# A change to a kernel

A Trainium2 kernel in Tile. Each change is traced through the code before it is run; then its result is given, and at the end why.

## The inputs

From the reference program:

~~~python
D_MODEL = 1024
BATCH = 1
SEQ = 2048
DEPTH = 1
HEAD_DIM = 64
N_HEADS_FOX = D_MODEL // (2 * HEAD_DIM)
N_HEADS_SB = D_MODEL // (2 * HEAD_DIM)
D_FOX = N_HEADS_FOX * HEAD_DIM
D_SB = N_HEADS_SB * HEAD_DIM
D_MIX = D_FOX + D_SB
N_IN = 3 * D_FOX + 3 * D_SB + N_HEADS_FOX
BLOCK_Q = 128
D_FF = int(round(8 * D_MODEL / 3 / 64)) * 64
CONV_WIDTH = 3
N_MOD = 6
EPS = 1e-6
kernel_name = 'hybrid_fox_stickbreaking_convffn_adaln'
_drawn_inputs = setup_inputs
def setup_inputs(seed: int = 0) -> dict:
    key = jax.random.key(seed)
    ks = jax.random.split(key, 16)
    L, D = DEPTH, D_MODEL
    f32 = jnp.float32
    def nrm(k, shape, s):
        return jax.random.normal(k, shape, f32) * s
    return {
        'x': nrm(ks[0], (BATCH, SEQ, D), 1.0),
        'c': nrm(ks[1], (BATCH, D), 1.0),
        'w_ada': nrm(ks[2], (L, D, N_MOD * D), D ** -0.5),
        'b_ada': nrm(ks[3], (L, N_MOD * D), 0.02),
        'g_attn': 1.0 + nrm(ks[4], (L, D), 0.02),
        'w_in': nrm(ks[5], (L, D, N_IN), D ** -0.5),
        'b_fgate': 2.0 + nrm(ks[6], (L, N_HEADS_FOX), 0.5),
        'g_out_fox': 1.0 + nrm(ks[7], (L, D_FOX), 0.02),
        'g_out_sb': 1.0 + nrm(ks[8], (L, D_SB), 0.02),
        'w_out': nrm(ks[9], (L, D_MIX, D), D_MIX ** -0.5),
        'g_mlp': 1.0 + nrm(ks[10], (L, D), 0.02),
        'w_up': nrm(ks[11], (L, D, 2 * D_FF), D ** -0.5),
        'conv_w': nrm(ks[12], (L, CONV_WIDTH, 2 * D_FF), CONV_WIDTH ** -0.5),
        'conv_b': nrm(ks[13], (L, 2 * D_FF), 0.02),
        'w_down': nrm(ks[14], (L, D_FF, D), D_FF ** -0.5),
        'g_final': 1.0 + nrm(ks[15], (D,), 0.02),
    }
def setup_inputs(seed=0):
    import zlib
    import numpy as np
    out = dict(_drawn_inputs(seed))
    spreads = {}
    factors = {'g_attn': 4.805,
     'g_out_fox': 7.924,
     'g_out_sb': 7.462,
     'g_mlp': 4.529,
     'conv_b': 5.551,
     'g_final': 2.85}
    for name, (base, spread) in spreads.items():
        noise = np.random.default_rng([zlib.crc32(name.encode()), seed]).standard_normal(out[name].shape)
        drawn = base * np.exp(spread * noise) if base else spread * noise
        out[name] = __import__('jax').numpy.asarray(drawn.astype(out[name].dtype))
    for name, factor in factors.items():
        out[name] = (out[name] * factor).astype(out[name].dtype)
    return out
~~~

## The kernel

This version passes the check below. Parts that the changes do not touch are left out, as marked.

~~~python
from contextlib import ExitStack, contextmanager, nullcontext
import concourse.bass as bass
import concourse.tile as tile
from concourse import mybir
from concourse._compat import with_exitstack
from concourse.masks import make_identity
F32 = mybir.dt.float32
F32R = mybir.dt.float32r
BF16 = mybir.dt.bfloat16
AF = mybir.ActivationFunctionType
ALU = mybir.AluOpType
PSUM = bass.MemoryType.PSUM
DRAM = bass.MemoryType.DRAM
P = 128
S = 2048
D = 1024
KT = D // P
HD = 64
NH = 8
NPAIR = 8
TB = 512
NTB = S // TB
DFF = 2752
NFULL = DFF // P
REST = DFF - NFULL * P
EPS = 1e-6
BIG = 1e30
@with_exitstack
def kernel_body(ctx: ExitStack, tc: tile.TileContext, x, c, w_ada, b_ada, g_attn, w_in, b_fgate,
# ... lines 30 to 33 left out
    def f(t):
        return t.bitcast(F32)
    def split(hi, lo, src, lo_engine=None):
        nc.scalar.activation(hi, src, AF.Copy)
        (lo_engine or nc.gpsimd).tensor_sub(lo, src, f(hi))
    const = ctx.enter_context(tc.tile_pool(name="const", bufs=1))
    dram = ctx.enter_context(tc.tile_pool(name="dram", bufs=1, space=DRAM))
    hs = [[dram.tile([P, 2, TB], F32, name=f"hs{t}_{k}") for k in range(KT)] for t in range(NTB)]
    os_ = [[dram.tile([P, TB], F32, name=f"os{p}_{t}") for t in range(NTB)] for p in range(NPAIR)]
    hms = [dram.tile([P, KT, 2 * TB], F32, name=f"hm{s}") for s in range(2)]
    gs = [[dram.tile([P if k < NFULL else REST, 2 * TB], F32, name=f"g{k}_{s}") for s in range(2)]
          for k in range(NFULL + 1)]
    wos = [dram.tile([P, 2, D], F32, name=f"wos{k}") for k in range(KT)]
    x1s = [dram.tile([P, D], F32, name=f"x1s{t}") for t in range(S // P)]
# ... lines 48 to 54 left out
    rstd = [dram.tile([2 * NPAIR, TB], F32, name=f"rstd{t}") for t in range(NTB)]
# ... lines 56 to 76 left out
    def rms_scale(pool, xts, tag, junk=None):
# ... lines 78 to 87 left out
        for _ in g:
            pass
    def interleave(main, n, fillers, follow):
        live = [[g, k, 0] for g, k, _ in fillers if g is not None]
        for i, _ in enumerate(main):
            tick()
            follow(i)
            for e in live:
                while e[2] < (i + 1) * e[1] / n:
                    e[2] += 1
                    if next(e[0], StopIteration) is StopIteration:
                        e[2] = 1 << 30
        for g, _, whole in fillers:
            if g is not None and whole:
                drain(g)
    pools = {}
    def open_pool(name, side=None, space=None):
        st = pools[name] = ExitStack()
        kw = dict(space=space) if space is not None else {}
        return st.enter_context(tc.tile_pool(name=name, bufs=1, side=side, reuse_waits="tile", **kw))
# ... lines 108 to 112 left out
    sl_ = open_pool("sl")
# ... lines 114 to 116 left out
    def bank(pool, tag, bufs):
        return pool.tile([P, 512], F32, name=f"ps_{tag}", tag=tag, bufs=bufs)
    pj = lambda: bank(psa, "pj", 2)
    qk = lambda: bank(psb, "qk", 2)
    pt = lambda: bank(psb, "pt", 3)
    pv = lambda: bank(psb, "pv", 1)
    def load_x(tb):
        xts = [px.tile([P, D], F32, name="xt", tag="xt", bufs=4) for _ in range(TB // P)]
        for i, xt in enumerate(xts):
            nc.sync.dma_start(xt, x[tb * TB + i * P:tb * TB + (i + 1) * P, :])
        return xts
# ... lines 128 to 131 left out
    def begin_block(tb):
        blocks.append(load_x(tb))
    def normalize_block(xts):
        junk = f(sb.tile([P, 2, 2 * 2 * P], F32R, name="at", tag="at", bufs=3)).rearrange("p a n -> p (a n)")
        r = rms_scale(px, xts, "a", junk)
        for i, xt in enumerate(xts):
# ... lines 138 to 140 left out
    def load_ada(g):
        for m in range(4):
# ... lines 143 to 149 left out
            elif m < 2:
                w = sb.tile(shape, F32, name="ada", tag="at", bufs=3)
# ... lines 152 to 157 left out
            adas.append(w)
    def load_raw(first, step):
        ws = []
        for m in range(2):
            w = sb.tile([P, 4, 2, P], F32, name="raws", tag="V", bufs=5)
            for k in range(4):
                r = (4 * m + k) * P
                nc.sync.dma_start(w[:, k], w_in[r:r + P, first:first + (step + 1) * P].rearrange(
                    "p (a n) -> p a n", n=P)[:, 0:step + 1:step, :])
# ... lines 167 to 169 left out
    @contextmanager
    def fixed():
        with ExitStack() as order:
            for ins in last.values():
                order.enter_context(tc.issue_after(ins))
            n = len(nc.cur_bb.bb.instructions)
            yield
        for ins in nc.cur_bb.bb.instructions[n:]:
            last[ins.engine] = ins
# ... lines 179 to 181 left out
    with fixed():
# ... lines 183 to 192 left out
    raws = {"qk": next(raw_qk)}
    load_ada(1)
    next(raw_qk)
# ... lines 196 to 198 left out
    raws["v"] = next(raw_v)
    next(raw_v)
# ... lines 201 to 206 left out
    def unpack_rows():
# ... lines 208 to 210 left out
        nc.vector.scalar_tensor_tensor(gba, cols[:, R_BA + KT:R_BA + 2 * KT], 1.0, cols[:, R_GA:R_GA + KT], ALU.add, ALU.mult)
# ... lines 212 to 215 left out
    class mod_cols:
# ... lines 217 to 221 left out
        def add(self, k0, k1):
# ... lines 223 to 225 left out
            for k in range(max(1, k0), k1):
                nc.vector.scalar_tensor_tensor(self.t, self.w[k], cs[:, k:k + 1], self.t, ALU.mult, ALU.add)
        def total(self, *ks):
            for k in ks:
                a, v = (self.t, ones[:, 0:1]) if k is None else (self.w[k], cs[:, k:k + 1])
                b = self.b[:, 4 * len(self.terms):][:, 0:4]
                self.terms.append(k)
                for i in range(4):
                    nc.tensor.matmul(b[:, i:i + 1], a[:, i // 2, i % 2 * P:(i % 2 + 1) * P], v, start=True, stop=True)
        def finish(self):
            g, n = self.g, len(self.terms)
            k2 = slice(2 * g, 2 * g + 2)
            m = sm.tile([P, 4], F32, name="msum", bufs=2)
            nc.vector.tensor_reduce(m, self.b[:, 0:4 * n].rearrange("p (j i) -> p i j", i=4),
                                    mybir.AxisListType.X, ALU.add)
            nc.vector.tensor_add(mod_a[:, 1, k2], m[:, 0:2], cols[:, R_BA + 2 * g:R_BA + 2 * g + 2])
            nc.vector.tensor_mul(m[:, 2:4], m[:, 2:4], cols[:, R_GA + 2 * g:R_GA + 2 * g + 2])
            nc.vector.tensor_add(mod_a[:, 0, k2], m[:, 2:4], gba[:, k2])
    def forget_sums():
# ... lines 245 to 255 left out
        for t in range(NTB):
# ... lines 257 to 259 left out
            nc.vector.tensor_tensor_scan(z, e, e, carry, ALU.add, ALU.bypass)
# ... lines 261 to 263 left out
    def load_w(kind, p):
        base = (0 if kind == "fox" else 3 * 512) + p * P
        def load(tag, kt, first, step):
            if (kind, p) == ("sb", 0):
                raw = raws[tag][kt]
            else:
                raw = sl_.tile([P, 2, P], F32, name=f"raw_{tag}", tag="wraw", bufs=3)
                nc.sync.dma_start(raw, w_in[kt * P:(kt + 1) * P, first:first + (step + 1) * P].rearrange(
                    "p (a n) -> p a n", n=P)[:, 0:step + 1:step, :])
# ... lines 273 to 275 left out
            lo = nc.vector if (kind, p) == ("sb", 0) else None
            split(w[:, 0], w[:, 1], raw, lo)
            if tag == "v" and (kind, p) == ("sb", 0):
                split(w_[:, 0, 2 * P:], w_[:, 1, 2 * P:], wfr[:, kt], lo)
            return w if tag == "qk" else w_
        def load_qk(kt):
            qk_.append(load("qk", kt, base, 4))
        def load_v():
            return [load("v", kt, base + 1024, 1) for kt in range(KT)] if p % 2 == 0 else None
# ... lines 285 to 300 left out
    def load_unit(kind, p, tb, res):
# ... lines 302 to 305 left out
        for h in range(2):
            rows = slice(h * HD, (h + 1) * HD)
            for r in range(2):
                half = slice(r * HD, (r + 1) * HD)
# ... lines 310 to 312 left out
        res.append((Q, K, V))
    def finish_proj(kind, p, tb, aq, w, hts, ak=None):
# ... lines 315 to 318 left out
        nc.scalar.activation(q2[:, 0], aq, AF.Copy, scale=-HD ** -0.5)
        nc.vector.scalar_tensor_tensor(q2[:, 1], aq, -HD ** -0.5, f(q2[:, 0]), ALU.mult, ALU.subtract)
        if direct:
            for h in range(2):
                for r in range(2):
                    nc.sync.dma_start(f(Q[r * HD:(r + 1) * HD, h]), f(q2[h * HD:(h + 1) * HD]))
        else:
            q_ = qs[kind, p, tb] = dram.tile([P, 2, 2, TB], F32, name=f"qk_{kind}{p}_{tb}", bufs=1)
            nc.sync.dma_start(q_[:, 0], f(q2))
        if ak is None:
# ... lines 329 to 333 left out
        k2 = staged()
        split(k2[:, 0], k2[:, 1], ak, nc.vector)
        if direct:
            for h in range(2):
                for r in range(2):
                    nc.sync.dma_start(f(K[r * HD:(r + 1) * HD, h]), f(k2[h * HD:(h + 1) * HD, r]))
        else:
            nc.sync.dma_start(qs[kind, p, tb][:, 1], f(k2))
        yield
        if p % 2 == 0:
# ... lines 344 to 347 left out
            step, width = (1, 2 * P + NH) if forget else (2, 2 * P)
# ... lines 349 to 352 left out
            for i in range(0, 4, step):
                av = pj()
                for t in range(step):
                    tok = slice((i + t) * P, (i + t + 1) * P)
# ... lines 357 to 365 left out
                av = av[:, 0:step * 2 * P].rearrange("p (t e h d) -> p t e h d", t=step, e=2, h=2)
                if kind == "sb":
                    nc.vector.tensor_copy(vr[:, i:i + step], av.rearrange("p t e h d -> p t (e h d)"))
                else:
                    if i == 0:
                        Vs = value_tiles()
                    for e, v in enumerate(Vs):
                        v = v[:, i:i + step]
                        split(v[:, :, :, 0:HD], v[:, :, :, HD:P], av[:, :, e], nc.vector)
# ... lines 375 to 386 left out
        if direct:
            results[kind, p].append((Q, K, V))
# ... lines 389 to 392 left out
    def steps_of_values(g, tb, vr, Vs):
# ... lines 394 to 399 left out
        before = value_tile(2 * g)
# ... lines 401 to 403 left out
        for e, v in enumerate(Vs):
            split(v[:, :, :, 0:HD], v[:, :, :, HD:P], dv[:, :, e])
    def proj(kind, p, tb, w):
        hts = []
        aq = pj()
        for kt in range(KT):
            h = h_tile()
            nc.sync.dma_start(f(h), hs[tb][kt])
            hts.append(h)
# ... lines 413 to 415 left out
        yield from finish_proj(kind, p, tb, aq, w, hts)
    def keep_warm(n):
        for _ in range(n):
            nc.tensor.matmul(warm[:, 0:2 * P], ones, edge[:, 0:2 * P], start=True, stop=True)
    def first_block(w):
        xts = blocks[0]
        with fixed():
            keep_warm(WARM[0])
        for i, xt in enumerate(xts):
            with fixed():
                normalize_block([xt])
        with fixed():
            unpack_rows()
            keep_warm(WARM[1])
        stage = [sb.tile([P, 2, TB], F32, name="xT", tag="K", bufs=5) for _ in range(KT // 2)]
        for kt in range(KT):
            b = pt()
            with fixed():
                for i, xt in enumerate(xts):
                    nc.tensor.transpose(b[:, i * P:(i + 1) * P], xt[:, kt * P:(kt + 1) * P], ident)
                nc.scalar.activation(stage[kt // 2][:, kt % 2], b, AF.Copy)
        aq, ak = pj(), qk()
        hts = []
        def stage_h(kt):
            hf = px.tile([P, TB], F32, name="hf_a", bufs=2)
            nc.scalar.activation(hf, stage[kt // 2][:, kt % 2], AF.Identity, scale=mod_a[:, 0, kt:kt + 1],
                                 bias=mod_a[:, 1, kt:kt + 1])
            h = h_tile()
            split(h[:, 0], h[:, 1], hf, nc.vector)
            nc.sync.dma_start(hs[0][kt], f(h))
            hts.append(h)
# ... lines 447 to 449 left out
        def do(fn, *args):
            with fixed():
# ... lines 452 to 457 left out
        do(ms[0].add, 0, DIRECT)
# ... lines 459 to 461 left out
        for g in range(KT // 2):
            m = ms[g + 1]
            if m:
                do(m.add, 0, 3)
# ... lines 466 to 470 left out
            if m:
                do(m.add, 3, DIRECT)
# ... lines 473 to 478 left out
        with fixed():
            w[1:] = [w[2]()]
        with fixed():
            normalize_block(blocks[1])
        g = finish_proj("sb", 0, 0, aq, w, hts, ak)
        for _ in range(SPLIT):
            next(g)
# ... lines 486 to 488 left out
    def stage_block(tb):
        xts = blocks[tb]
        stages[tb] = []
        for kt in range(KT):
# ... lines 493 to 495 left out
            for i, xt in enumerate(xts):
                nc.tensor.transpose(b[:, i * P:(i + 1) * P], xt[:, kt * P:(kt + 1) * P], ident)
            scale, bias = mod_a[:, 0, kt:kt + 1], mod_a[:, 1, kt:kt + 1]
            if kt % 2:
                nc.vector.tensor_scalar(t[:, 1], b, scale, bias, ALU.mult, ALU.add)
            else:
                nc.scalar.activation(t[:, 0], b, AF.Identity, scale=scale, bias=bias)
            stages[tb].append(t[:, kt % 2])
            yield
    def norm_proj(tb, w):
        if tb > 1:
            yield from stage_block(tb)
        else:
            for _ in range(KT):
# ... lines 510 to 514 left out
        for kt in range(KT):
            h = h_tile()
            split(h[:, 0], h[:, 1], stages[tb][kt], nc.vector if kt % 2 else None)
            nc.sync.dma_start(hs[tb][kt], f(h))
            hts.append(h)
# ... lines 520 to 523 left out
        yield from finish_proj("sb", 0, tb, aq, w, hts)
    def logits(cw, qcols, hl, Q, K):
        b = qk()
        nc.tensor.matmul(b[:, :cw], Q[:, hl, 0, qcols], K[:, hl, :cw], start=True, stop=False)
        marks.append(nc.tensor.matmul(b[:, :cw], Q[:, hl, 1, qcols], K[:, hl, :cw], start=False, stop=True).ins)
        return b
    def weighted(o, kts, blk, V, hl, first, last, diag):
        b = pt()
        at = sb.tile([P, 2, 2 * 2 * P], F32R, name="at", tag="at", bufs=3)
        order = [(1, 0), (0, 0), (0, 1), (1, 1)]
        for i, (kk, qi) in enumerate(order):
            if not (diag and i == 0):
                nc.tensor.transpose(b[:, i * P:(i + 1) * P], blk(kts[kk], qi), ident)
# ... lines 537 to 550 stand in the diff
        for ch in range(n - 1, -1, -1):
            at = []
            for qi in range(2):
                need = min(512, (2 * j + qi + 1) * P - ch * 512)
                b = logits(max(need, 2 * P), slice((qc + qi) * P, (qc + qi + 1) * P), hl, Q, K[ch])
                r = sx.tile([P, 512], F32, name="r", bufs=7)
                a = sx.tile([P, 512], F32, name="a", bufs=7)
                nc.scalar.activation(r[:, :need], b[:, :need], AF.Sigmoid)
                nc.scalar.activation(a[:, :need], b[:, :need], AF.Sigmoid, scale=-1.0)
                if right[qi] is None:
                    nc.gpsimd.affine_select(out=a[:, need - P:need], in_=a[:, need - P:need], pattern=[[-1, P]],
                                            base=-1, channel_multiplier=1, compare_op=ALU.is_ge, fill=0.0)
                rev = a[:, 0:need][:, ::-1]
                nc.vector.tensor_tensor_scan(rev, r[:, 0:need][:, ::-1], rev,
                                             0.0 if right[qi] is None else right[qi][:, 0:1], ALU.mult, ALU.add)
                right[qi] = a
                at.append(a)
            yield
            nk = min(4, 2 * j + 2 - 4 * ch)
            for m in range(0, nk, 2):
                kts = [4 * ch + m, 4 * ch + m + 1]
                weighted(o, kts, lambda kt, qi: at[qi][:, (kt - 4 * ch) * P:(kt - 4 * ch + 1) * P], V, hl,
                         ch == n - 1 and m == 0, ch == 0 and m == nk - 2, kts[0] == 2 * j)
                yield
    def load_sums(p):
        sums = [[], []]
        for t in range(0, NTB, 2):
            for h in range(2):
                b = px.tile([P, D], F32, name="Fb", tag="xt", bufs=4)
                nc.sync.dma_start(b, fs[2 * p + h:2 * p + h + 1, t * TB:(t + 2) * TB].to_broadcast([P, D]))
                sums[h] += [b[:, 0:TB], b[:, TB:D]]
        return sums
    def fox_head(j, qc, hl, Q, K, V, o, Fb, ls):
        n = (2 * j + 2 + 3) // 4
        rows_ = []
        for qi in range(2):
            W = (2 * j + qi + 1) * P
            a = sx.tile([P, S], F32, name="p", bufs=4)
            mn = None
            for ch in range(n):
                need = min(512, W - ch * 512)
                b = logits(max(need, 2 * P), slice((qc + qi) * P, (qc + qi + 1) * P), hl, Q, K[ch])
                sl = slice(ch * 512, ch * 512 + need)
                m2 = sx.tile([P, 1], F32, name="mn", bufs=8)
# ... lines 595 to 602 stand in the diff
                mn = m2
            nc.scalar.activation(a[:, 0:W], a[:, 0:W], AF.Exp, scale=-1.0, bias=mn, accum_out=ls[:, hl, qc + qi:qc + qi + 1])
            rows_.append(a)
            yield
        for m in range(0, 2 * j + 2, 2):
# ... lines 608 to 614 stand in the diff
        for d in deferred:
            d[1] -= n
        while deferred and deferred[0][1] <= 0:
            deferred.pop(0)[0]()
    def attend(kind, p, tb, res, Fbs):
        Q = res[tb][0]
        K = [r[1] for r in res]
        V = [r[2] for r in res]
        oT = sb.tile([P, TB], F32, name="oT", bufs=2)
        last_unit = (kind, p, tb) == units[-1]
        if kind == "fox":
            ls = sx.tile([P, 2, 4], F32, name="ls", bufs=2)
        mp = p if kind == "fox" else p + 4
        def head_var(j2):
            sq = (sx.tile([P, 2 * P], F32, name="sq", bufs=1) if kind == "sb" else
                  px.tile([P, TB], F32, name="sq", tag="z", bufs=2)[:, 0:2 * P])
            cols_ = slice(j2 * 2 * P, (j2 + 1) * 2 * P)
            nc.gpsimd.tensor_mul(sq, oT[:, cols_], oT[:, cols_])
            def reduce():
                b = bank(psd, "t", 2) if last_unit and j2 else pt()
                for t in range(2):
                    nc.tensor.matmul(b[:, 2 * t:2 * t + 2], sq[:, t * P:(t + 1) * P], headsel, start=True, stop=True)
                v = var[tb][:, 2 * j2:2 * j2 + 2, 2 * mp:2 * mp + 2]
                bv = b[:, 0:4].rearrange("p (t h) -> p t h", t=2)
                if kind == "fox":
                    l = ls[:, :, 2 * j2:2 * j2 + 2]
                    nc.vector.scalar_tensor_tensor(l, l, EPS, l, ALU.mult, ALU.mult)
                    nc.vector.scalar_tensor_tensor(v, bv, 1.0 / HD, l.rearrange("p h t -> p t h"), ALU.mult, ALU.add)
                else:
                    nc.vector.tensor_scalar(v, bv, 1.0 / HD, EPS, ALU.mult, ALU.add)
            deferred.append([reduce, 13])
        for j2 in range(2):
            j = 2 * tb + j2
            for hl in range(2):
                o = pv()
                if kind == "sb":
                    yield from sb_head(j, 2 * j2, hl, Q, K, V, o)
# ... lines 652 to 658 stand in the diff
        yield
    def fold_out(gt):
        for kt in range(KT):
            raw = wide()
            nc.sync.dma_start(raw, w_out[kt * P:(kt + 1) * P, :])
            for n in range(2):
                sl = slice(n * TB, (n + 1) * TB)
                nc.vector.scalar_tensor_tensor(raw[:, sl], raw[:, sl], cols[:, R_GF + kt:R_GF + kt + 1], gt[:, sl],
                                               ALU.mult, ALU.mult)
                w = h_tile()
                split(w[:, 0], w[:, 1], raw[:, n * TB:(n + 1) * TB])
                nc.sync.dma_start(wos[kt][:, :, n * TB:(n + 1) * TB], f(w))
                yield
    def late_mod():
        cr = f(h_tile())[0:2 * NFULL + 1].rearrange("p a (b n) -> p (a b) n", b=4)[:, 0:4]
        for k in range(4):
            src = conv_w[k] if k < 3 else conv_b[0]
            for i in range(2):
                base = i * DFF
                nc.sync.dma_start(cr[i * NFULL:(i + 1) * NFULL, k],
                                  src[base:base + NFULL * P].rearrange("(t p) -> t p", p=P))
                nc.sync.dma_start(cr[2 * NFULL:2 * NFULL + 1, k, i * REST:(i + 1) * REST],
                                  src[base + NFULL * P:base + DFF].rearrange("(t p) -> t p", t=1))
# ... lines 682 to 687 left out
        for part, gate in late:
            wsum = wide()
            for kt in range(KT):
                w = wide()
                nc.sync.dma_start(w, w_ada[kt * P:(kt + 1) * P, part * D:(part + 1) * D])
                for n in range(0, D, 512):
                    sl = slice(n, n + 512)
                    if kt == 0:
                        nc.gpsimd.tensor_scalar_mul(wsum[:, sl], w[:, sl], cs[:, 0:1])
                    else:
                        nc.scalar.activation(w[:, sl], w[:, sl], AF.Copy, scale=cs[:, kt:kt + 1])
                        nc.gpsimd.tensor_add(wsum[:, sl], wsum[:, sl], w[:, sl])
                yield
            if gate is not None:
                gt = wide()
                nc.sync.dma_start(gt, b_ada[0:1, part * D:(part + 1) * D].to_broadcast([P, D]))
# ... lines 704 to 708 left out
                if gate == 0:
                    yield from fold_out(gt)
# ... lines 711 to 719 left out
        nc.vector.scalar_tensor_tensor(mod_m[:, 0], mod_m[:, 0], 1.0, cols[:, R_GM:R_GM + KT], ALU.add, ALU.mult)
        yield
    units = [(k, p, tb) for k in ("sb", "fox") for p in range(4) for tb in range(NTB)]
    weights = {}
    results = {}
    def proj_gen(u):
        kind, p, tb = u
        if tb == 0:
            weights[kind, p] = load_w(kind, p)
            results[kind, p] = []
# ... lines 730 to 733 left out
        kind, p, tb = u
# ... lines 735 to 738 left out
        kind, p, tb = u
# ... lines 740 to 742 left out
    projected = [0, 1]
    def project():
        for u in units[1:]:
            for _ in proj_gen(u):
                projected[0] += 1
                yield
            projected[1] += 1
    ahead = project()
# ... lines 751 to 754 left out
    def pace(i):
        n = attend_steps(units[i])
        due = sum(proj_steps(u) for u in units[:i + 2])
        total = sum(proj_steps(u) for u in units)
        done = sum(weight(u) for u in units[START:i])
        span = sum(weight(u) for u in units[START:STOP])
        base = sum(proj_steps(u) for u in units[:START + 1])
        first = projected[0]
        for m in range(1, n + 1):
            yield max(first + (due - first) * min(1.0, m / (0.8 * n)),
                      base + (total - base) * (done + weight(units[i]) * m / n) / span if i >= START else 0)
    LAG, ENDQ = 12, 16
    LATE, PER = 12, 3
    START, STOP = 3, 30
    HT = 2 * P
    NU = S // HT
    mixes = {u: [] for u in range(NU)}
    wo = [[] for _ in range(NPAIR)]
    def head_root(tb):
        v = var[tb].rearrange("p t h -> p (t h)")
        nc.scalar.activation(v, v, AF.Sqrt)
        nc.vector.reciprocal(v, v)
# ... lines 777 to 803 stand in the diff
        return [t[:, 0], t[:, 1]]
    def out_matmuls(u, b, t, n, pp):
        for p in (2 * pp, 2 * pp + 1):
            for i, (a, bb) in enumerate(((0, 0), (0, 1), (1, 0))):
                nc.tensor.matmul(b, mixes[u][p][:, a, t * P:(t + 1) * P], wo[p][n][:, bb],
                                 start=p == 0 and i == 0, stop=p == NPAIR - 1 and i == 2)
    def add_out(b, xt, n):
        nc.vector.tensor_add(xt[:, n * 512:(n + 1) * 512], b, xt[:, n * 512:(n + 1) * 512])
    def load_res(u, t, xt):
        row = u * HT + t * P
        nc.sync.dma_start(xt, x[row:row + P, :])
    def big4(name):
        return big.tile([P, 2, TB], F32R, name=name, tag="big", bufs=20)
    def halves(t):
        return [t[:, i].rearrange("p (w n) -> p w n", w=2) for i in range(2)]
# ... lines 819 to 860 stand in the diff
            return pool.tile([P, 2, HT], F32, name="hf_m", tag="hf", bufs=3)
        return px.tile([P, TB], F32, name="hf_m", tag="hf_a", bufs=2).rearrange("p (k n) -> p k n", k=2)
    class finish_out:
        def __init__(self, u, xts, pool):
            self.u, self.xts, self.pool = u, xts, pool
            self.ss = pool.tile([P, 2], F32, name="ss_m", bufs=2)
        def square(self, t, junk):
            nc.scalar.activation(junk, self.xts[t], AF.Square, accum_out=self.ss[:, t:t + 1])
        def scale(self):
            nc.scalar.activation(self.ss, self.ss, AF.Sqrt, bias=epsc, scale=1.0 / D)
            nc.vector.reciprocal(self.ss, self.ss)
            for t, xt in enumerate(self.xts):
                nc.vector.tensor_scalar_mul(xt, xt, self.ss[:, t:t + 1])
        def turn(self, k2, b):
            for k in range(2):
                kt = 2 * k2 + k
                for t, xt in enumerate(self.xts):
                    nc.tensor.transpose(b[:, (2 * k + t) * P:(2 * k + t + 1) * P], xt[:, kt * P:(kt + 1) * P], ident)
        def modulate(self, k2, b):
            hf = hf_tile(self.pool)
            for k in range(2):
# ... lines 882 to 888 stand in the diff
    ends = {}
    weights["sb", 0], results["sb", 0] = load_w("sb", 0), []
    first_block(weights["sb", 0])
    load_unit(*units[0], results["sb", 0])
    loaded_units = [1]
    close_pool("mod")
    sx = open_pool("sx", side="right")
    lm = late_mod()
    Fbs = None
    tail = None
    big = orp = None
    for i, u in enumerate(units):
        kind, p, tb = u
        nxt = units[i + 1] if i + 1 < len(units) else None
        if u == ("sb", 1, 0):
            forget_sums()
            next(lm)
        if u == ("fox", 0, 0):
            tick(1 << 20)
            close_pool("sx")
            sx = open_pool("fx", side="right")
        if i == 14 or (kind == "fox" and tb == 0 and p):
            Fbs = load_sums(p if kind == "fox" else 0)
        n = attend_steps(u)
        if i >= len(units) - 2:
# ... lines 914 to 925 stand in the diff
                with tc.issue_after(marks[max(0, len(marks) - 1 - LAG)]) if START <= i < ENDQ else nullcontext():
                    if next(ahead, 1) is not None:
                        break
# ... lines 929 to 935 stand in the diff
    ORDER = {1: [(t, n, 2 * h + q) for h in range(2) for t in range(2) for n in range(2) for q in range(2)],
             NU - 1: [(t, n, q) for n in range(2) for t in range(2) for q in range(4)]}
    TURN = [(t, n, q) for t in range(2) for n in range(2) for q in range(4)]
    banks = {}
    def chunk(u, c):
        t, n, q = ORDER.get(u, TURN)[c]
        if (t, n) not in banks:
            banks[t, n] = bank(psc, "bc", 2) if u == 1 and t == 0 else bank(psd, "o", 4)
        with fixed():
            out_matmuls(u, banks[t, n], t, n, q)
        return t, n, q
# ... lines 947 to 958 stand in the diff
        head_root(2)
        ends[0].scale()
    close_pool("psb")
    psd = open_pool("psd", space=PSUM)
# ... lines 963 to 983 stand in the diff
        chunk(1, c)
        if c == 4:
            tick(1 << 20)
        with fixed():
            for fn in jobs.get((1, c), ()):
                fn()
    close_pool("fx", "px", "sb")
    ho = open_pool("hop0", side="right")
    wp = open_pool("wup", side="right")
    up_ = open_pool("up", side="right")
    def res_tile(t):
        return up_.tile([P, SB + 2], F32, name="x1y", tag="y", bufs=3)[:, 0:SB] if t == 0 else up_.tile(
            [P, SB], F32, name="x1u", tag="u", bufs=3)
    def odd_tiles():
        for _ in range(4):
            yield up_.tile([P, 2, HT], F32R, name="mixs", tag="snap", bufs=4)
        yield from two(up_.tile([P, SB + 2], F32R, name="mixy", tag="y", bufs=3))
        yield from two(up_.tile([P, SB], F32R, name="mixu", tag="u", bufs=3))
    def load_rows(u):
        res[u] = [res_tile(t) for t in range(2)]
# ... lines 1004 to 1013 stand in the diff
        xhs[j] = ho.tile([P, 2, SB], F32, name="xh", bufs=2)
        for i in range(2):
            nc.sync.dma_start(xhs[j][:, i], hms[sblk][:, j + i * NK])
    def h_operands(j, sub):
        xh = xhs[j]
        tt = ho.tile([P, 2, TB], F32, name="tt", bufs=1)
        t4 = wp.tile([P, TB], F32, name="t4", tag="ws", bufs=3)
# ... lines 1021 to 1023 left out
        def put(s, src):
# ... lines 1025 to 1028 left out
            else:
                t = big4("op")
            split(t[:, 0], t[:, 1], src, nc.vector)
# ... lines 1032 to 1051 left out
    def load_up(col_sets):
        raw = wp.tile([P, KT, P], F32, name="wuraw", bufs=3)
        at = 0
        for col, n in col_sets:
            nc.sync.dma_start(raw[:, :, at:at + n], w_up[:, col:col + n].rearrange("(k p) n -> p k n", p=P))
            at += n
        return raw
    def w_split(s):
        w = wp.tile([P, 2, NK, P], F32R, name="wu", bufs=7)
        split(w[:, 0], w[:, 1], s, nc.vector)
# ... lines 1062 to 1078 left out
        yield w_split(a12)
        yield w_split(a22)
    first = {}
    def raw_first():
        first["raw"] = load_pair(0)
        first["gen"] = w_operands(0, first["raw"])
        first["ws"] = []
    def split_first():
        first["ws"].append(next(first["gen"]))
    load_rows(1)
    job(1, 13, lambda: head_scale(2, bank(psd, "t", 2), orp))
    job(3, 1, head_root, 3)
    job(3, 5, lambda: head_scale(3, bank(psc, "bc", 2), orp))
    hgen = []
    job(4, 13, load_h, 0, 0)
    job(4, 15, lambda: hgen.append(h_operands(0, nc.gpsimd)))
    job(5, 2, load_h, 0, 1)
    for c in range(2, 16, 2):
        job(5, c, lambda: next(hgen[0]))
    job(5, 6, raw_first)
    for c in range(1, 14, 2):
        job(6, c, split_first)
    job(6, 2, load_h, 0, 2)
    for u in range(1, NU):
        if u > 1:
            job(u, 0, rows_done, u - 1, 1)
            job(u, 0, lambda u=u: ends[u - 1].scale())
        if u > 1:
            for k2 in range(4):
                job(u, 6 + 2 * k2, lambda u=u, k2=k2: turn_rows(u - 1, k2, bank(psd, "t", 2)))
# ... lines 1109 to 1117 stand in the diff
            t, n, q = chunk(u, c)
            with fixed():
                if ORDER.get(u, TURN)[c + 1:c + 2] != [(t, n, q + 1)] and (u > 1 or q in (3,)):
                    add_out(banks.pop((t, n)), res[u][t], n)
                for fn in jobs.get((u, c), ()):
                    fn()
    close_pool("orp")
    spare = open_pool("spare")
    def bank_a():
        return bank(psd, "o", 4)
    def bank_c():
        return bank(psd, "t", 2)
# ... lines 1130 to 1133 left out
    def snap():
        return up_.tile([P, TB], F32, name="snap", bufs=4)
    def y_tile():
        return up_.tile([P, SB + 2], F32, name="y", bufs=3)
    T0, T1 = slice(2, TB + 2), slice(TB + 2, SB + 2)
    def pair_first(ws, yg, yv, after):
        banks = [bank(psd, "o", 4), bank(psd, "o", 4), bank(psd, "o", 4), bank(psd, "o", 4),
                 bank(psd, "t", 2), bank(psd, "t", 2), bank(psc, "bc", 2)]
        for j in range(NK):
            for s in (1, 4, 6, 0, 2, 5, 3):
                product(banks[s], ws[s], obs[j][s], j, j == 0, j == NK - 1)
            if j == 1 and after is not None:
# ... lines 1146 to 1148 left out
        nc.scalar.activation(p1, b1, AF.Copy)
# ... lines 1150 to 1156 left out
    def pair(ws, nxt, yg, yv):
        def run(b, s, first):
            for j in range(NK):
                product(b, ws[s], obs[j][s], j, first and j == 0, j == NK - 1)
            if nxt is not None:
                later.append(next(nxt))
# ... lines 1163 to 1166 left out
        nc.scalar.activation(p1, a, AF.Copy)
# ... lines 1168 to 1172 left out
        nc.scalar.activation(yg[:, T0], a, AF.Copy)
# ... lines 1174 to 1183 left out
    def conv_tile(y, idx, sblk):
# ... lines 1185 to 1189 left out
        u = up_.tile([P, SB], F32, name="u", bufs=3)
        nc.scalar.activation(u, y[:, 2:SB + 2], AF.Identity, scale=conv[:, 2, idx:idx + 1],
                             bias=conv[:, 3, idx:idx + 1])
        nc.vector.scalar_tensor_tensor(u, y[:, 1:SB + 1], conv[:, 1, idx:idx + 1], u, ALU.mult, ALU.add)
        nc.vector.scalar_tensor_tensor(u, y[:, 0:SB], conv[:, 0, idx:idx + 1], u, ALU.mult, ALU.add)
        return u
    def finish_last():
        rows_done(NU - 1, 1)
        ends[NU - 1].scale()
        for k2 in range(4):
            turn_rows(NU - 1, k2, bank(psc, "bc", 2))
    halo = up_.tile([P, 2 * NFULL + 1, 2], F32, name="halo")
    for sblk in range(2):
        after = None
# ... lines 1204 to 1210 left out
        else:
            gen = w_operands(0)
            ws = []
            for j in range(NK):
                load_h(sblk, j)
                drain(h_operands(j, nc.gpsimd))
                ws.extend(next(gen) for _ in range(2 if j < 3 else 1))
        for ci in range(NFULL):
            nxt = w_operands(ci + 1) if ci + 1 < NFULL else None
            yg, yv = y_tile(), y_tile()
            if ci == 0:
                pair_first(ws, yg, yv, after)
                ws = list(nxt)
            else:
                ws = pair(ws, nxt, yg, yv)
# ... lines 1226 to 1238 left out
        nc.scalar.activation(p1, a, AF.Copy)
# ... lines 1240 to 1243 left out
        nc.scalar.activation(y[:, T0], a, AF.Copy)
# ... lines 1245 to 1248 left out
        sg = up_.tile([P, SB], F32, name="u", bufs=3)
# ... lines 1250 to 1254 left out
    def load(k, tb):
# ... lines 1256 to 1263 left out
        split(w[:, 0], w[:, 1], wraw, nc.vector)
        if n == P:
            split(g[:, 0], g[:, 1], graw)
        else:
            nc.scalar.activation(g[:, 0], graw, AF.Copy)
# ... lines 1269 to 1275 left out
    for tb in range(NTB):
        if tb == 0:
            nc.sync.dma_start(gm, gate_m)
            nc.sync.dma_start(gf, g_final.rearrange("(o n) -> o n", o=1).to_broadcast([P, D]))
        banks = [[bank(psd, "o", 4) for _ in range(2)] for _ in range(2)]
        banks += [[bank(psd, "t", 2) for _ in range(2)], [bank(psc, "bc", 2) for _ in range(2)]]
        def step(k, g, w, t, n):
# ... lines 1283 to 1286 left out
        tail = []
        for k in range(NKD):
            g, w = load(k, tb)
            if k >= NKD - LAST:
                tail.append((k, g, w))
                continue
            for t in range(4):
                for n in range(2):
                    step(k, g, w, t, n)
        for t in range(4):
            row = tb * 4 + t
            xt = de.tile([P, D], F32, name="xo", bufs=4)
            nc.sync.dma_start(xt, x1s[row])
            ss = de.tile([P, 2], F32, name="sl_f", bufs=4)
            r = de.tile([P, 1], F32, name="r_f", bufs=4)
            for n in range(2):
                sl = slice(n * TB, (n + 1) * TB)
                for k, g, w in tail:
                    step(k, g, w, t, n)
                y = de.tile([P, TB], F32, name="yo", bufs=4)
                nc.vector.tensor_mul(y, banks[t][n], gm[:, sl])
                nc.vector.tensor_add(xt[:, sl], xt[:, sl], y)
                junk = de.tile([P, TB], BF16, name="junk_f", bufs=2)
                nc.scalar.activation(junk, xt[:, sl], AF.Square, accum_out=ss[:, n:n + 1])
# ... lines 1311 to 1313 left out
            for n, q in enumerate((nc.sync, nc.scalar)):
                sl = slice(n * TB, (n + 1) * TB)
                nc.vector.scalar_tensor_tensor(xt[:, sl], xt[:, sl], r, gf[:, sl], ALU.mult, ALU.mult)
                q.dma_start(out[row * P:(row + 1) * P, sl], xt[:, sl])
    close_pool("end", "down", "psd", "psc")
_INS = ['x', 'c', 'w_ada', 'b_ada', 'g_attn', 'w_in', 'b_fgate', 'g_out_fox', 'g_out_sb', 'w_out', 'g_mlp', 'w_up',
        'conv_w', 'conv_b', 'w_down', 'g_final']
def kernel(**inputs):
# ... lines 1322 to 1324 left out
    from concourse import mybir as _mybir
    from concourse.bass_utils import run_bass_kernel_spmd as _run
    nc = _bacc.Bacc("TRN2", target_bir_lowering=False, num_devices=1, dynamic_dma_scratch_size=1024)
    arrays, args = {}, []
    for name in _INS:
        a = _np.ascontiguousarray(inputs[name])
        arrays[f"in_{name}_dram"] = a
        args.append(nc.dram_tensor(f"in_{name}_dram", a.shape, _mybir.dt.from_np(a.dtype), kind="ExternalInput").ap())
    args.append(nc.dram_tensor("out_dram", (1, S, D), F32, kind="ExternalOutput").ap())
# ... lines 1334 to 1336 left out
    return r.results[0]["out_dram"]
~~~

## The check

Each version is built for the chip and then run in the instruction-level simulator with its race detector on. The run must end, and the outputs must be finite and agree with the reference within bounds. A version can fail by a data race, a semaphore race, a deadlock, NaN or inf, wrong values, a read of memory that it has not written, or a refusal by the build. The simulator fills memory that was never written with NaN and refuses most reads of bytes that still belong to an earlier tile. Tile gives a tile its slot at its first write; tiles of one tag take their slots in the order in which the code first writes them, while other ready work may be reordered; a deadlock over slots is found when the kernel is built. The race detector takes semaphore waits and drains, with what follows from them, as order. Queue order serves between TensorE's matmuls and transposes, except in the row-tile case below; on another engine it does not order a compute instruction's write after an earlier compute instruction's read, whatever the distance. It also counts as data races, when nothing orders them, two engines on one PSUM bank and 32-partition quadrant, reads included; two matmuls from different row tiles of one tiling mode into one bank and quadrant; and two Pool instructions in which different Q7 cores both read or both write the same 16 partitions, the cores being counted from each operand's start partition. A wait on an engine's compute instruction covers its earlier compute instructions. Most reads of SBUF or PSUM bytes last written under another tensor's name are refused, padding included.

## Change 1, to the kernel above

~~~diff
--- before.py
+++ after.py
@@ -537,14 +537,15 @@
         lo = P if diag else 0
         if diag:
             nc.scalar.activation(at[:, :, 0:P], edge[:, 0:2 * P].rearrange("p (a n) -> p a n", n=P), AF.Copy)
-        nc.scalar.activation(at[:, 0, lo:], b[:, lo:], AF.Copy)
-        nc.vector.tensor_sub(at[:, 1, lo:], b[:, lo:], f(at[:, 0, lo:]))
+        copies = [nc.scalar.activation(at[:, 0, lo:], b[:, lo:], AF.Copy).ins,
+                  nc.vector.tensor_sub(at[:, 1, lo:], b[:, lo:], f(at[:, 0, lo:])).ins]
         for kk, kt in enumerate(kts):
             for w in range(2):
                 rhs = at[:, w].rearrange("p (s q) -> p s q", q=P)[:, 0:4:3, :] if kk else at[:, w, P:3 * P]
                 m = nc.tensor.matmul(o[:, 0:2 * P], V[kt // 4][:, kt % 4, hl, :], rhs,
                                      start=first and kk == 0 and w == 0, stop=last and kk == 1 and w == 1)
         sums.append(m.ins)
+        step[:] = [m.ins] + copies
     def sb_head(j, qc, hl, Q, K, V, o):
         n = (2 * j + 2 + 3) // 4
         right = [None, None]
@@ -595,8 +596,9 @@
                 add = Fb[ch]
                 if ch == n - 1:
                     add = px.tile([P, TB], F32, name="Fd", tag="hf_a", bufs=2)
-                    nc.gpsimd.affine_select(out=add[:, :need], in_=Fb[ch][:, :need], pattern=[[-1, need]],
-                                            base=need - P, channel_multiplier=1, compare_op=ALU.is_ge, fill=BIG)
+                    mask[:] = [nc.gpsimd.affine_select(
+                        out=add[:, :need], in_=Fb[ch][:, :need], pattern=[[-1, need]], base=need - P,
+                        channel_multiplier=1, compare_op=ALU.is_ge, fill=BIG).ins]
                 nc.vector.tensor_tensor_reduce(out=a[:, sl], in0=b[:, :need], in1=add[:, :need], scale=1.0,
                                                scalar=3e38 if mn is None else mn, op0=ALU.add, op1=ALU.min,
                                                accum_out=m2)
@@ -608,7 +610,7 @@
             weighted(o, [m, m + 1], lambda kt, qi: rows_[qi][:, kt * P:(kt + 1) * P], V, hl, m == 0, m == 2 * j,
                      m == 2 * j)
             yield
-    sums = []
+    sums, step, mask = [], [], []
     deferred = []
     marks = []
     def tick(n=1):
@@ -652,7 +654,7 @@
                 else:
                     yield from fox_head(j, 2 * j2, hl, Q, K, V, o, Fbs[hl], ls)
                 o2 = sb.tile([HD, 2 * P], F32, name="o2", bufs=2)
-                nc.scalar.activation(o2, o[HD:P, 0:2 * P], AF.Copy)
+                step[1] = nc.scalar.activation(o2, o[HD:P, 0:2 * P], AF.Copy).ins
                 nc.vector.tensor_add(oT[hl * HD:(hl + 1) * HD, j2 * 2 * P:(j2 + 1) * 2 * P], o[0:HD, 0:2 * P], o2)
             head_var(j2)
         nc.sync.dma_start(os_[mp][tb], oT)
@@ -777,27 +779,29 @@
     def head_scale(tb, b, pool):
         v = var[tb].rearrange("p t h -> p (t h)")
         nc.tensor.transpose(b[0:8 * NPAIR, 0:P], v, ident)
-        r = pool.tile([P, HT], F32, name="rs", tag="r", bufs=2)[0:8 * NPAIR, 0:P] if pool is orp else pool.tile(
+        r = pool.tile([P, HT], F32, name="rs", tag="r", bufs=5)[0:8 * NPAIR, 0:P] if pool is orp else pool.tile(
             [8 * NPAIR, P], F32, name="rs", bufs=1)
         nc.vector.tensor_copy(r, b[0:8 * NPAIR, 0:P])
         for t in range(4):
             nc.sync.dma_start(rstd[tb][:, t * P:(t + 1) * P], r[2 * NPAIR * t:2 * NPAIR * (t + 1)])
     blends = [(u, p) for u in range(NU) for p in range(NPAIR)]
     fetched = []
-    def fetch(n):
-        while len(fetched) < min(n, len(blends)):
-            u, p = blends[len(fetched)]
-            tb, sl = u // 2, slice((u % 2) * HT, (u % 2 + 1) * HT)
-            o = orp.tile([P, HT], F32, name="o", bufs=3)
-            nc.sync.dma_start(o, os_[p][tb][:, sl])
-            r = orp.tile([P, HT], F32, name="r", bufs=2)
-            nc.sync.dma_start(r, rstd[tb][2 * p:2 * p + 2, sl].rearrange("h (d n) -> h d n", d=1).to_broadcast(
-                [2, HD, HT]))
-            fetched.append((o, r))
-    def blend(u, p, m):
-        o, r = fetched[u * NPAIR + p]
-        nc.gpsimd.tensor_mul(o, o, r)
-        split(m[:, 0], m[:, 1], o, nc.vector)
+    rooms = {}
+    def fetch(u, p):
+        while len(fetched) <= min(u * NPAIR + p, len(blends) - 1):
+            u_, p_ = blends[len(fetched)]
+            tb, sl = u_ // 2, slice((u_ % 2) * HT, (u_ % 2 + 1) * HT)
+            m = next(rooms[u_])
+            nc.sync.dma_start(f(m[:, 1]), os_[p_][tb][:, sl])
+            r = orp.tile([P, HT], F32, name="r", bufs=5)
+            for h in range(2):
+                nc.sync.dma_start(r[h * HD:(h + 1) * HD],
+                                  rstd[tb][2 * p_ + h:2 * p_ + h + 1, sl].to_broadcast([HD, HT]))
+            fetched.append((m, r))
+    def blend(u, p):
+        m, r = fetched[u * NPAIR + p]
+        nc.gpsimd.tensor_mul(r, r, f(m[:, 1]))
+        split(m[:, 0], m[:, 1], r, nc.vector)
         mixes[u].append(m)
     def two(t):
         t = t[:, 0:D].rearrange("p (a w n) -> p a w n", a=2, w=2)
@@ -819,42 +823,52 @@
     def even_tiles():
         while True:
             yield from halves(big4("mix"))
-    def tail_steps():
-        fetch(2)
-        tiles = even_tiles()
-        blend(0, 0, next(tiles))
+    @contextmanager
+    def behind():
+        with ExitStack() as order:
+            for ins in step + mask:
+                order.enter_context(tc.issue_after(ins))
+            yield
+    def first_mix():
+        rooms[0] = even_tiles()
+        fetch(0, 4)
         for n in range(2):
             for p in range(NPAIR):
                 wo[p].append(big4(f"wo{p}_{n}"))
-        for p in range(NPAIR):
-            if p:
-                blend(0, p, next(tiles))
-            for q in range(2):
-                k, n = (2 * p + q) % NPAIR, (2 * p + q) // NPAIR
-                nc.sync.dma_start(f(wo[k][n]), wos[k][:, :, n * TB:(n + 1) * TB])
-            fetch(p + 3)
+        for i in range(13):
+            if i < 8:
+                for p in (2 * i % NPAIR, 2 * i % NPAIR + 1):
+                    nc.sync.dma_start(f(wo[p][i // 4]), wos[p][:, :, i // 4 * TB:(i // 4 + 1) * TB])
+            if i >= 5:
+                with behind():
+                    blend(0, i - 5)
+                if i < 8:
+                    fetch(0, i)
             yield
+    def first_out():
         xts = [f(sb.tile([P, 2, TB], F32R, name="x0", tag="K", bufs=5)).rearrange("p a n -> p (a n)"),
                f(sb.tile([P, 4, 2, P], F32R, name="x0", tag="V", bufs=5)).rearrange("p a b n -> p (a b n)")]
         q = sb.tile([P, 2, 2, TB], F32R, name="mixq", tag="Q", bufs=2)
+        rooms[1] = (q[:, p // 2, p % 2].rearrange("p (w n) -> p w n", w=2) if p < 4 else next(rooms[0])
+                    for p in range(NPAIR))
         for t in range(2):
             load_res(0, t, xts[t])
-        for p in range(4):
-            blend(1, p, q[:, p // 2, p % 2].rearrange("p (w n) -> p w n", w=2))
-            fetch(8 + p + 3)
-            yield
+        fetch(1, 3)
         for _ in range(IDLE):
             yield
         for t in range(2):
             for n in range(2):
                 b = bank(psc, "bc", 2)
                 for pp in range(4):
-                    with tc.issue_after(sums[-1]):
+                    with behind():
                         out_matmuls(0, b, t, n, pp)
                     yield
-                add_out(b, xts[t], n)
+                with behind():
+                    add_out(b, xts[t], n)
+                    blend(1, 2 * t + n)
             nc.sync.dma_start(x1s[t], xts[t])
         res[0] = xts
+        fetch(1, 7)
         yield
     def hf_tile(pool):
         if pool is not sx:
@@ -882,7 +896,7 @@
                 kt = 2 * k2 + k
                 nc.scalar.activation(hf[:, k], b[:, k * HT:(k + 1) * HT], AF.Identity, scale=mod_m[:, 0, kt:kt + 1],
                                      bias=mod_m[:, 1, kt:kt + 1])
-            nc.sync.dma_start(hms[self.u // 4][:, 2 * k2:2 * k2 + 2, self.u % 4 * HT:(self.u % 4 + 1) * HT], hf)
+            nc.scalar.dma_start(hms[self.u // 4][:, 2 * k2:2 * k2 + 2, self.u % 4 * HT:(self.u % 4 + 1) * HT], hf)
     SB = 2 * TB
     IDLE = 6
     res = {}
@@ -914,12 +928,16 @@
             head_root(i - len(units) + 2)
             head_scale(i - len(units) + 2, pt(), sx)
         if nxt is None:
+            tail = first_out()
+        if i == len(units) - 2:
+            for _ in ahead:
+                projected[0] += 1
             drain(lm)
             close_pool("sl", "psa")
             psc = open_pool("psc", side="right", space=PSUM)
             big = open_pool("big")
             orp = open_pool("orp")
-            tail = tail_steps()
+            tail = first_mix()
         goals = list(pace(i))
         def follow(m):
             while projected[0] < goals[min(m, n - 1)]:
@@ -929,7 +947,7 @@
             if nxt and projected[1] > i + 1 and loaded_units[0] == i + 1:
                 loaded_units[0] += 1
                 load_unit(*nxt, results[nxt[:2]])
-        interleave(attend(kind, p, tb, results[kind, p], Fbs), n, [(lm if i >= LATE else None, PER, False), (tail, 13 + 16 + IDLE, True)], follow)
+        interleave(attend(kind, p, tb, results[kind, p], Fbs), n, [(lm if i >= LATE else None, PER, False), (tail, 17 + IDLE if nxt is None else 13, True)], follow)
         while nxt and loaded_units[0] == i + 1:
             next(ahead, None)
             follow(n)
@@ -947,12 +965,10 @@
     for c in range(4):
         with tc.issue_after(sums[2 * c - 8]):
             chunk(1, c)
-    tiles = even_tiles()
     for p in range(4, NPAIR):
         with fixed():
-            blend(1, p, next(tiles))
-            fetch(8 + p + 3)
-    with fixed(), tc.issue_after(sums[-1]):
+            blend(1, p)
+    with fixed(), behind():
         ends[0] = finish_out(0, res[0], sx)
         for t in range(2):
             ends[0].square(t, f(sx.tile([P, S], F32R, name="junk_m", tag="p", bufs=4))[:, 0:D])
@@ -963,21 +979,24 @@
     def turn_rows(u, k2, b):
         ends[u].turn(k2, b)
         ends[u].modulate(k2, b)
-    def blend_next(u, p, tiles):
-        blend(u, p, next(tiles))
-        fetch(u * NPAIR + p + 3)
+    def blend_next(u, p):
+        blend(u, p)
+        if p + 5 < NPAIR:
+            fetch(u, p + 5)
     def second_tiles():
-        for _ in range(2):
-            yield from halves(big4("mix"))
+        for _ in range(4):
+            yield next(rooms[0])
         t = ho.tile([P, 2, SB], F32R, name="mixh", tag="xh", bufs=2)
         for i in range(2):
             yield from two(t[:, i])
     jobs = {}
     def job(u, c, fn, *args):
         jobs.setdefault((u, c), []).append(lambda: fn(*args))
-    tiles = second_tiles()
+    rooms[2] = second_tiles()
+    job(1, 4, fetch, 2, 3)
+    job(1, 8, fetch, 2, 7)
     for p in range(NPAIR):
-        job(1, 4 + p * 3 // 2, blend_next, 2, p, tiles)
+        job(1, (6, 7, 8, 9, 11, 12, 13, 14)[p], blend, 2, p)
     for k2 in range(4):
         job(1, 4 + k2, lambda k2=k2: turn_rows(0, k2, bank(psd, "t", 2)))
     for c in range(4, 8):
@@ -1004,10 +1023,10 @@
         for t, xt in enumerate(res[u]):
             load_res(u, t, xt)
     def rows_done(u, t):
-        nc.sync.dma_start(x1s[2 * u + t], res[u][t])
         if t == 0:
             ends[u] = finish_out(u, res[u], up_)
         ends[u].square(t, up_.tile([P, D], BF16, name="junk_m", tag="hf", bufs=3))
+        nc.scalar.dma_start(x1s[2 * u + t], res[u][t])
     NK = KT // 2
     xhs = {}
     def load_h(sblk, j):
@@ -1109,9 +1128,10 @@
         if u + 1 < NU:
             job(u, 13, load_rows, u + 1)
             if u > 1:
-                tiles = odd_tiles() if u % 2 == 0 else even_tiles()
+                rooms[u + 1] = odd_tiles() if u % 2 == 0 else even_tiles()
+                job(u, 0, fetch, u + 1, 4)
                 for p in range(NPAIR):
-                    job(u, 2 * p, blend_next, u + 1, p, tiles)
+                    job(u, 3 + p * 3 // 2, blend_next, u + 1, p)
         job(u, 9 if u not in ORDER else 12, rows_done, u, 0)
     for u in range(1, NU):
         for c in range(8 if u == 1 else 0, 16):
~~~

### Trace

1. Hunks, in order.
- `weighted`, `fox_head`, `attend`: record instruction handles in `step` and `mask`.
- `head_scale`: the `orp` form takes tag "r" with bufs=5.
- `fetch(u, p)`: DMAs `os_` into `m[:, 1]` of a tile from `rooms[u_]`, and `rstd` into `r` (bufs=5, two DMAs). The "o" tag goes.
- `blend`: multiplies into `r`, then splits from `r`.
- `behind`, `first_mix`, `first_out`: replace `tail_steps`. `add_out` and blends move behind handles.
- `modulate`, `rows_done`: stores move to the ACT queue.
- Main loop: `sl`/`psa` close and `psc`/`big`/`orp` open at i=30. Filler lengths become 13 and 17+IDLE.
- Unit-1 and later job tables: `fetch` and `blend` at new chunk numbers.

2. Handles. At i=30 earlier fox units have filled `step` with three entries and `mask` with one. `step[1] = ...` is an item assignment on the closure list. The later `def step(k, g, w, t, n)` rebinds the name only after the last use of `behind`. Every handle names an already traced instruction, so these edges alone close no loop.

3. Early closing. Is any projection still using `psa` at i=30? `for _ in ahead` exhausts the generator first, and `drain(lm)` follows. STOP=30 already aims the pace at the full total by the end of unit 29. The interior of `load_unit` is left out; its visible tiles are Q, K, V. PSUM holds psb 2+3+1 and psc 2, eight banks. `orp` was 3+2 KiB and is now 5 KiB, so no growth there.

4. Filler counts. `first_mix` yields for i=0..12, 13 times. `first_out` yields 6, then 2·2·4=16, then 1, giving 23 = 17+6. Both are drained anyway.

5. Tag "big", 20 slots. `fetch(0, 4)` takes three mix tiles, sixteen `wo` follow, and `fetch(0, 6)` takes the twentieth. `fetch(1, 7)` at the end of `first_out` takes numbers 21 and 22, after all unit-0 matmuls are traced. `second_tiles` takes 23 and 24, reusing unit-0 slots. At (3,0) `fetch(4, 4)` takes three more: units 1 and 2 have finished by (2,15). These close.

6. Data in `m` and `r`. The DMA fills `f(m[:, 1])`, Pool multiplies it with `r` into `r`, ACT writes `m[:, 0]` from `r`, and DVE writes `m[:, 1]` from `r` and `m[:, 0]`. Each byte is written before its read, and the framework orders the overwrites. `rstd[1]` is produced by `head_scale` at i=31, before `fetch(2, 3)` at (1,4). `rstd[2]` comes at (1,13), before (3,0). `rstd[3]` comes at (3,5), before (5,0). Values are sound.

7. Who now holds an "r" slot? Formerly `nc.gpsimd.tensor_mul(o, o, r)` was the only reader, so Pool alone released it. Now `split(m[:, 0], m[:, 1], r, nc.vector)` reads it on ACT and last on DVE. A slot is released only after that DVE subtraction.

8. Tag "r" at unit 1. (1,4) fetches (2,0..3). Blends 0 and 1 run at c=6 and 7. At c=8, `fetch(2, 7)` wants four more while 2 and 3 are live: six against five. The sixth first write is an SP DMA, and `blend(2, 2)`, traced later in the same block, needs nothing behind it on SP. Pool, ACT and DVE can proceed and free the slot, so SP merely waits. At (1,13) the blend of p=6 is registered ahead of `head_scale(2)`; only p=7 is live. Closed.

9. Tag "r" at unit 3, where `job(3, 5, lambda: head_scale(3, bank(psc, "bc", 2), orp))` stands.
- c=0: `fetch(4, 4)` gives r0..r4, five live.
- c=3 (p=0: 3+0): blend 0, then `fetch(4, 5)`; live r1..r5.
- c=4 (p=1: 3+1): blend 1, then `fetch(4, 6)`; live r2..r6, five of five.
- c=5: `head_scale` takes `rs`, tag "r", the sixth. Its first write is `nc.vector.tensor_copy(r, ...)`.
- c=6 (p=2: 3+3): blend 2, the first that could release r2.

10. May DVE run the subtraction of blend 2 ahead of that copy? Jobs run under `with fixed():`, which enters `tc.issue_after(ins)` for the last instruction of each engine, then sets `last[ins.engine] = ins`. In chunk 5 of `TURN`, (0,1,1) is followed by (0,1,2), so no `add_out` is emitted. The printed jobs put nothing else on DVE there, and `last` for DVE becomes the `rs` copy. The subtraction for r2 at c=6 therefore has an edge behind the copy. The copy needs the slot of r2 (or r3..r6, all blended later), and r2 needs the subtraction. That is a cycle.

11. Does this contradict the passing version, which had two live "r" of two when `rs` was asked for at (3,5)? There r(4,3) was waiting for the Pool multiply only. Pool's chain does not pass through the DVE copy, so the multiply ran, the slot came free and the copy went on. The new DVE reader in `blend` is exactly what removes that escape.

12. Remaining places. Unit 2's `fetch(3, 4)` uses snap and y tiles; y holds res1, res2 and the mix, three of three, and res3 at (2,13) follows the last turn of res1 at (2,12). The ACT-queue stores read tiles whose writers the framework tracks. Moving `x1s` after `square` keeps the store before the `scale` that overwrites the tile, as traced.

13. Weighing. The slot cycle at unit 3, chunk 5 does not depend on timing: fixed edges and slot counts alone make it. Slot deadlocks are found at build, before any value or race can be seen. No earlier fault was found. The forecast is a deadlock over tag "r" between the `rs` copy and the split of `blend(4, 2)`.

Verdict before the run: it deadlocks (chance of passing: 4 in 100).

### Result

The version deadlocked.

~~~text
DeadlockException: Deadlock detected!
Tile rs_20206 (needed by I-20207, InstTensorCopy from kernel.py::784) is waiting for a slot of tag 'r' of pool 'orp' (bufs=5); all of that tag's slots are held by r_20143, r_20147, r_20152, r_20180, r_20195.
If the tiles on a line above must be live at the same time, raise bufs= for their tag or give some of them another tag.
  line 1354, in kernel: with _tile.TileContext(nc, schedule_with_timeline_sim=True) as tc:
~~~

## Trying a fix

Steps 9 and 10 found this fault. rs_20206, needed by the copy I-20207, is the sixth tile of "r" (bufs=5). The holders r_20143, r_20147, r_20152, r_20180 and r_20195 are r2 to r6. The copy must follow a blend that leaves four live tiles.

~~~diff
--- before.py
+++ after.py
@@ -1108,5 +1108,5 @@
     job(1, 13, lambda: head_scale(2, bank(psd, "t", 2), orp))
     job(3, 1, head_root, 3)
-    job(3, 5, lambda: head_scale(3, bank(psc, "bc", 2), orp))
+    job(3, 8, lambda: head_scale(3, bank(psc, "bc", 2), orp))
     hgen = []
     job(4, 13, load_h, 0, 0)
~~~

Blend 2 and the last fetch leave r3 to r7 at chunk 6; blend 3 at chunk 7 leaves four, so `rs` is the fifth at chunk 8. No blend shares that chunk. `rstd[3]` is still written before `fetch(6, 4)` at (5,0), the "bc" bank is otherwise idle, and no space is added. The risk is a second fault in the later units or the reordered stores that the build stop hid, perhaps in left-out tile choices. A pass is the likelier outcome. Chance of passing: 73 in 100.

The patched version passed the check.

The run confirms that `head_scale(3)` at (3,8) lets every slot request be met, and that no second fault shows; the patched version was not run on a chip. "The copy must follow a blend" is too strong: a slot outside tag "r" would also do. The patch cures the fault. It gives up only the earlier place of the `rs` copy, and the printed job at (1,13) needs no mending.

## Why change 1 failed

The rule comes from the code and the message: a tile that asks for a slot of a full tag must not be ordered ahead of every read that could free one. Before the change the only reader of `r` was the Pool multiply, which does not wait for VectorE's `rs` copy, so a slot came free even with both in use.

On a chip. The build stops while the instructions are being ordered, so no program exists and nothing reaches a chip.

The trace in hindsight. Steps 9 to 11 decided the case, and they hold.

The message shows the slot state but not the `issue_after` edge, which comes from the code. Step 3 rests partly on the left-out interior of `load_unit`, and step 10 on the printed jobs only. The pass of the patched version settles the doubts closed in steps 5, 8 and 12, as far as the simulator goes.

To carry over. When a change makes a tile's last reader run on another engine, or keeps more tiles of a tag live, check each other tile of that tag. If the tag is full when such a tile asks for a slot, and pinned order or a chain of waits, on one engine or across several, puts its first write ahead of a use that each tile holding a slot still needs, the build deadlocks.
